# A change to a kernel

A Trainium2 kernel in raw Bass. Each change is traced through the code before it is run; then its result is given, and at the end why.

## The inputs

From the reference program:

~~~python
D_MODEL = 1024
BATCH = 1
SEQ = 256
DEPTH = 2
GRID_W = 64
CTX_LEN = 256
RET_HEADS = 4
RET_QK_HEAD = 128
RET_V_HEAD = 256
RET_QK_WIDTH = RET_HEADS * RET_QK_HEAD
RET_V_WIDTH = RET_HEADS * RET_V_HEAD
CONV_WIDTH = 1024
CONV_TAPS = 3
D_FF = 2816
CHUNK = 128
N_MOD = 9
ROPE_BASE = 10000.0
NORM_EPS = 1e-6
IN_SECTIONS = (RET_QK_WIDTH, RET_V_WIDTH, RET_QK_WIDTH, RET_V_WIDTH, CONV_WIDTH, CONV_WIDTH, CONV_WIDTH, D_MODEL, D_MODEL)
IN_WIDTH = 2 * RET_QK_WIDTH + 2 * RET_V_WIDTH + 3 * CONV_WIDTH + 2 * D_MODEL
KV_WIDTH = RET_QK_WIDTH + RET_V_WIDTH
kernel_name = "hybrid_retention_shortconv_macaron_dit"
_drawn_inputs = setup_inputs
def setup_inputs(seed: int = 0) -> dict:
    key = jax.random.key(seed)
    ks = jax.random.split(key, 20)
    def nrm(k, shape, scale=1.0):
        return jax.random.normal(k, shape, jnp.float32) * scale
    base_decay = jnp.log1p(-jnp.power(2.0, -5.0 - jnp.arange(RET_HEADS, dtype=jnp.float32)))
    return {
        "x": nrm(ks[0], (BATCH, SEQ, D_MODEL)),
        "c": nrm(ks[1], (BATCH, D_MODEL)),
        "ctx": nrm(ks[2], (BATCH, CTX_LEN, D_MODEL)),
        "c_ctx": nrm(ks[3], (D_MODEL,)),
        "norm_w": 1.0 + nrm(ks[4], (DEPTH, 3, D_MODEL), 0.05),
        "w_mod": nrm(ks[5], (DEPTH, D_MODEL, N_MOD * D_MODEL), 0.3 * D_MODEL ** -0.5),
        "b_mod": nrm(ks[6], (DEPTH, N_MOD * D_MODEL), 0.02),
        "ffn1_w_up": nrm(ks[7], (DEPTH, D_MODEL, 2 * D_FF), D_MODEL ** -0.5),
        "ffn1_w_down": nrm(ks[8], (DEPTH, D_FF, D_MODEL), D_FF ** -0.5),
        "w_in": nrm(ks[9], (DEPTH, D_MODEL, IN_WIDTH), D_MODEL ** -0.5),
        "ret_log_decay": base_decay[None, None, :] * (1.0 + nrm(ks[10], (DEPTH, 2, RET_HEADS), 0.05)),
        "conv_w": nrm(ks[11], (DEPTH, CONV_TAPS, CONV_WIDTH), CONV_TAPS ** -0.5),
        "w_ret_out": nrm(ks[12], (DEPTH, RET_V_WIDTH, D_MODEL), RET_V_WIDTH ** -0.5),
        "w_conv_out": nrm(ks[13], (DEPTH, CONV_WIDTH, D_MODEL), CONV_WIDTH ** -0.5),
        "w_out": nrm(ks[14], (DEPTH, D_MODEL, D_MODEL), D_MODEL ** -0.5),
        "ffn2_w_up": nrm(ks[15], (DEPTH, D_MODEL, 2 * D_FF), D_MODEL ** -0.5),
        "ffn2_w_down": nrm(ks[16], (DEPTH, D_FF, D_MODEL), D_FF ** -0.5),
        "final_norm_w": 1.0 + nrm(ks[17], (D_MODEL,), 0.05),
    }
def setup_inputs(seed=0):
    import zlib
    import numpy as np
    out = dict(_drawn_inputs(seed))
    spreads = {}
    factors = {'c_ctx': 3.007, 'norm_w': 2.982}
    for name, (base, spread) in spreads.items():
        noise = np.random.default_rng([zlib.crc32(name.encode()), seed]).standard_normal(out[name].shape)
        drawn = base * np.exp(spread * noise) if base else spread * noise
        out[name] = __import__('jax').numpy.asarray(drawn.astype(out[name].dtype))
    for name, factor in factors.items():
        out[name] = (out[name] * factor).astype(out[name].dtype)
    return out
~~~

## The kernel

This version passes the check below. Parts that the changes do not touch are left out, as marked.

~~~python
import math
from contextlib import ExitStack
import numpy as np
import concourse.bass as bass
from concourse import mybir
F32 = mybir.dt.float32
F32R = mybir.dt.float32r
ACT = mybir.ActivationFunctionType
ALU = mybir.AluOpType
AXX = mybir.AxisListType.X
P = 128
D = 1024
KT = D // P
NX = 256
NC = 256
DEPTH = 2
HEADS, DK, DV = 4, 128, 256
FF = 2816
JF = FF // P
# ... lines 20 to 22 left out
UW = 1024
SLOTS = 4
# ... lines 25 to 28 left out
VT_BMOD = (0, 128)
# ... lines 30 to 33 left out
CM_W = 3200
def constants():
# ... lines 36 to 41 left out
    mix = np.zeros((P, CM_W), np.float32)
# ... lines 43 to 60 left out
HALF = 256
GROUP = 256
class Acc:
    def __init__(self, bank, use):
        self.bank, self.use = bank, use
class Stage:
    def __init__(self, kind, layer, T, which=0):
        self.kind, self.layer, self.T, self.which = kind, layer, T, which
        self.segs = T // NX
        self.cols = slice(0, T)
        self.split = 0
        self.halves = []
class Plan:
# ... lines 74 to 80 stand in the diff
    def acc(self, bank):
        self.uses[bank] += 1
        return Acc(bank, self.uses[bank])
def slots_of_mods(stages):
    regions, now = [], []
    for s in stages:
        if s.kind == "up" and not (s.layer == 1 and s.which == 1):
            now += [s.u + c for c in range(4, 2 * JF) if c % 4 != 3]
        elif s.kind == "down" and s.layer == 0:
            now += [s.u + c for c in range(3 * (KT - 1)) if c % 3 != 2]
        elif s.kind == "conv" and s.layer == 0:
            now += [s.u + c for c in range(1, 24) if c % 3 != 1]
        elif s.kind == "gates" and s.layer == 0:
# ... lines 94 to 98 left out
    return regions
def plan():
    p = Plan()
# ... lines 102 to 114 stand in the diff
        last = layer == DEPTH - 1
        T2 = NX if last else NX + NC
        ffn(layer, NX + NC, 0)
        stage("k", layer, NX + NC, 4)
        stage("q", layer, T2, 4)
        stage("v", layer, NX + NC, 8)
        s = stage("ret", layer, T2, 0)
        s.nP, s.nO = (2, 1) if last else (3, 2)
        p.score += s.nP * HEADS
# ... lines 124 to 135 stand in the diff
    sec, k = 2, 0
    for region in slots_of_mods(p.stages):
        for n, u in enumerate(region):
# ... lines 139 to 146 left out
    def totals(first, count):
        for u in range(first, first + count):
# ... lines 149 to 151 left out
    for at, s in enumerate(p.stages):
        after = p.stages[at + 1] if at + 1 < len(p.stages) else None
# ... lines 154 to 160 left out
        elif s.kind in ("up", "k"):
# ... lines 162 to 191 left out
        elif s.kind in ("g", "conv", "gates"):
# ... lines 193 to 196 left out
        elif s.kind in ("down", "out"):
# ... lines 198 to 227 left out
def build(nc, x, c, ctx_in, c_ctx, norm_w, w_mod, b_mod, up1, down1, w_in, log_decay, conv_w,
          w_ret, w_conv, w_out, up2, down2, final_w, keep_in, mix_in, out):
    pl = plan()
    stages = pl.stages
    es = ExitStack()
    cursor = [1152]
    def place(name, shape, dt=F32, at=None):
        size = 4 * int(np.prod(shape[1:]))
        if at is None:
            at = cursor[0]
            cursor[0] += (size + 31) // 32 * 32
        return nc.alloc_sbuf_tensor_at(name, shape, dt, offset=at)
    H = place("H", [P, KT, 512])
    XN = place("XN", [P, KT, 2, 512], F32, cursor[0])
    Y = place("Y", [P, KT, 2, 512], F32R)
    zone = cursor[0]
    cursor[0] += 98304
    Z = place("Z", [P, JF, 2, 512], F32R, zone)
    R = place("R", [P, KT, 2, 512], F32R, zone)
    CM = place("CM", [P, CM_W], F32, zone)
    G4 = place("G4", [P, 4, 512], F32, zone + 4 * CM_W)
    PX = place("PX", [P, 2, 4, 256], F32, zone + 4 * CM_W)
    PC = place("PC", [P, 2, 2, 256], F32, zone + 4 * CM_W + 8192)
    C = place("C", [P, KT, 2, 512], F32R, zone + 32768)
    DEC = place("DEC", [P, HEADS, 4, 256], F32, zone + 32768)
    O = place("O", [P, KT, 512], F32, zone + 32768 + 16384)
    KTT = place("KTT", [P, HEADS, 512], F32, zone + 65536)
    QTT = place("QTT", [P, HEADS, 512], F32, zone + 65536 + 8192)
    V = place("V", [P, 4, HEADS * DV], F32, zone + 65536 + 16384)
    M = place("M", [P, KT, 2, 512], F32R, zone + 65536)
# ... lines 258 to 262 left out
    ADAROWS = place("ADAROWS", [P, 2, 2, GROUP], F32, zone + 83968)
    SCW = place("SCW", [P, KT, 32], F32, zone + 88064)
# ... lines 265 to 267 left out
    RAW = [place(f"RAW{s}", [P, UW]) for s in range(SLOTS)]
    HI = [place(f"HI{s}", [P, UW], F32R) for s in range(SLOTS)]
    LO = [place(f"LO{s}", [P, UW], F32R) for s in range(SLOTS)]
    TMP = place("TMP", [P, 4, 512])
    SQACC = place("SQACC", [P, 512])
    RB = place("RB", [P, 512])
    CV = place("CV", [P, 512])
    U = place("U", [P, 2, 258])
    MODACC = place("MODACC", [P, 2, UW])
# ... lines 277 to 279 left out
    ONES = place("ONES", [P, P])
    VT = place("VT", [P, 256])
    MODS = place("MODS", [P, DEPTH * SECTIONS, 2, KT])
    AMUL = place("AMUL", [P, 2, KT])
    GATE = place("GATE", [P, 2, KT])
# ... lines 285 to 290 left out
    with es:
        B = [es.enter_context(nc.psum_tensor(f"bank{i}", [P, 512], F32)) for i in range(8)]
        def sem(name):
            return es.enter_context(nc.semaphore(name))
        raw_landed = [sem(f"raw_landed{s}") for s in range(SLOTS)]
        mod_landed = [sem(f"mod_landed{s}") for s in range(2)]
        drained = [sem(f"drained{b}") for b in range(8)]
        wm_landed = [sem(f"wm_landed{b}") for b in range(16)]
# ... lines 299 to 304 stand in the diff
            sem("prod_done"), sem("ophi_done"), sem("oplo_done"), sem("mix_done"))
        sq_done, sqsum_done, ss_done, rb_done = (
            sem("sq_done"), sem("sqsum_done"), sem("ss_done"), sem("rb_done"))
        y_done, yhi_done, ylo_done, amul_done, gate_set = (
            sem("y_done"), sem("yhi_done"), sem("ylo_done"), sem("amul_done"), sem("gate_set"))
        rot_done, rope_part, rope_done = sem("rot_done"), sem("rope_part"), sem("rope_done")
        exp_done, dec_part, dec_done = sem("exp_done"), sem("dec_part"), sem("dec_done")
        score_done, ov_done, osq_done, osum_done, on_done = (
            sem("score_done"), sem("ov_done"), sem("osq_done"), sem("osum_done"), sem("on_done"))
        hss_done, hrb_done = sem("hss_done"), sem("hrb_done")
        mod_step, mod_fin, mod_sum, mods_ready = (
            sem("mod_step"), sem("mod_fin"), sem("mod_sum"), sem("mods_ready"))
# ... lines 317 to 331 left out
        def drain_wait(eng, acc):
            eng.wait_ge(drained[acc.bank], acc.use)
# ... lines 334 to 348 left out
        def _(sp):
            def load(u, src):
                if u >= SLOTS:
                    sp.wait_ge(lo_done, u - SLOTS + 1)
                dst = RAW[u % SLOTS][:, 0:unit_words(u)].rearrange("p (k n) -> p k n", k=src.shape[1])
# ... lines 354 to 362 left out
            for s in stages:
                if s.kind == "ada":
                    up_s, wu = follows(s), UP[0][0]
                    def load_mod(b):
                        g, sec, k0 = b // 4, 1 - b % 4 // 2, 4 * (b % 2)
# ... lines 368 to 390 left out
                elif s.kind == "down":
                    w = DOWN[s.which][s.layer]
                    for cc in range(s.n):
                        k0 = KT * (cc % 3)
# ... lines 395 to 413 left out
                        sp.dma_start(out[0, t * P:(t + 1) * P, :], OROWS[:, t, :]).then_inc(out_stored, 16)
                    sp.wait_ge(out_stored, 32)
# ... lines 416 to 423 stand in the diff
            def mod_total(u):
                if u in pl.totals:
# ... lines 426 to 428 left out
                    mm(B[5][:, 0:64], CK[:, CK_QS:CK_QS + P], MR[:], start=True, stop=True).then_inc(mod_sum, 1)
            def unit(s, cc, acc, X, k0=0, nk=KT, first=True, end=True):
                u = s.u + cc
                mod_total(u)
                if first:
# ... lines 434 to 441 stand in the diff
                    if h == 0:
                        bank_wait(pe, s.acc[cc])
                pe.wait_ge(lo_done, s.u + 2)
                y = KT * s.halves[h]
                for k in range(KT):
                    pe.wait_ge(yhi_done, y + k + 1)
                    for cc in range(2):
                        for w in (HI, LO):
                            mm(B[cc][:, cols], w[(s.u + cc) % SLOTS][:, k * P:(k + 1) * P], Y[:, k, 0, cols],
# ... lines 451 to 458 stand in the diff
                    between()
            def first_four(s, between=None):
                for cc in range(4):
                    mod_total(s.u + cc)
                for h, cols in enumerate(HCOLS):
                    first_pair(s, h, cols, h == 1, between if h == 0 else None)
                    for cc in (2, 3):
# ... lines 466 to 468 left out
                        for k in range(KT):
                            ins = block_mm(B[cc][:, cols], (s.u + cc) % SLOTS, k, Y, k, cols, k == 0, k == KT - 1)
# ... lines 471 to 489 left out
            for s in stages:
                T = s.T
                if s.kind == "ada":
                    up_s = follows(s)
                    def modulation(b):
# ... lines 495 to 499 left out
                        for kk in range(4):
                            ins = mm(B[acc.bank][32 * kk:32 * kk + 32, 0:GROUP], SCW[:, 4 * (b % 2) + kk, :],
# ... lines 502 to 504 left out
                    def columns(g, sec):
# ... lines 506 to 508 left out
                        for m in range(2):
                            ins = mm(B[acc.bank][:, 2 * m:2 * m + 2], ADAROWS[:, g % 2, sec, m * P:(m + 1) * P],
# ... lines 511 to 700 left out
                elif s.kind in ("down", "out"):
# ... lines 702 to 748 left out
                    else:
# ... lines 750 to 753 left out
                        for t in range(2):
                            mm(B[0][:, 2 * t:2 * t + 2], SQACC[:, t * P:(t + 1) * P], ONES[:, 0:2],
                               start=True, stop=False)
                            ins = mm(B[0][:, 2 * t:2 * t + 2], CV[:, t * P:(t + 1) * P], ONES[:, 0:2],
# ... lines 758 to 760 left out
        def _(act):
            A = nc.scalar.activation
# ... lines 763 to 783 left out
            def square(s, n, h, acc):
                cols = s.cols if h is None else HCOLS[h]
                drain_wait(act, acc)
                if n == 0:
# ... lines 788 to 790 left out
                    dst = SQACC[:, cols]
                elif n == KT - 1:
                    dst = CV[:, cols]
                else:
                    if n > 2:
                        act.wait_ge(sqsum_done, s.add[n - 2, None])
                    dst = TMP[:, n % 2, cols]
                A(dst, H[:, n, cols], ACT.Square).then_inc(sq_done, 1)
            def root(s, h):
                cols, acc = HCOLS[h], s.ss_acc[h]
                act.wait_ge(ss_done, s.halves[h] + 1)
                A(RB[:, cols], B[4][:, 0:HALF], ACT.Sqrt, bias=EPST[:, 0:1], scale=1.0 / D).then_inc(drained[acc.bank], 1)
            def y_hi(s, h, ks):
                cols = HCOLS[h]
                which = 2 * s.which if s.kind == "up" else 1
                shift = MODS[:, SECTIONS * s.layer + 3 * which, h, :]
# ... lines 807 to 812 stand in the diff
                else:
                    act.wait_ge(prod_done, product)
                A(X[:, o - s.o, 0, s.cols], TMP[:, 2 + o % 2, s.cols], ACT.Copy).then_inc(ophi_done, 1)
            def mix_load(s):
                if s.kind == "k":
                    act.wait_ge(unit_done, s.u)
                    act.dma_start(CM[:], mix_in).then_inc(mixc_landed, 16)
            for src, r in ((c[0], 0), (c_ctx, KT)):
                act.dma_start(CROWS[r:r + KT, :], src.rearrange("(r p) -> r p", p=P)).then_inc(c_landed, 16)
# ... lines 822 to 840 left out
            for s in stages:
                T, cols = s.T, s.cols
# ... lines 843 to 882 left out
                    rows_out(3, 0)
                    y0(6, 7)
                elif s.kind == "up":
# ... lines 886 to 892 stand in the diff
                            A(TMP[:, o % 2, cols], B[s.acc[cc].bank][:, cols], ACT.Silu
# ... lines 894 to 900 stand in the diff
                    for n in range(KT - s.split):
                        for part in range(pt):
# ... lines 903 to 925 left out
                elif s.kind == "k" or s.kind == "q":
                    scale = DK ** -0.5 if s.kind == "k" else 1.0
# ... lines 928 to 933 stand in the diff
                elif s.kind == "v":
                    act.wait_ge(mixc_landed, 16 * (s.layer + 1))
# ... lines 936 to 952 left out
                elif s.kind == "ret":
# ... lines 954 to 964 left out
                    def head_root(h):
                        if h:
                            act.wait_ge(on_done, s.on + 2 * h)
                        act.wait_ge(hss_done, s.hh + h + 1)
                        A(RB[:, cols], B[7][:, cols], ACT.Sqrt, bias=EPST[:, 0:1], scale=1.0 / DV
                          ).then_inc(drained[7], 1)
# ... lines 971 to 977 left out
                    head_root(3)
                elif s.kind == "g":
# ... lines 980 to 990 stand in the diff
                elif s.kind == "conv":
# ... lines 992 to 998 stand in the diff
                            A(TMP[:, n % 2, cols], B[s.acc[cc].bank][:, cols], ACT.Copy
# ... lines 1000 to 1011 stand in the diff
                            A(TMP[:, n % 2, cols], B[s.acc[cc].bank][:, cols], ACT.Sigmoid
# ... lines 1013 to 1019 stand in the diff
                            A(CV[:, cols], B[s.acc[cc].bank][:, cols], ACT.Sigmoid
                              ).then_inc(drained[s.acc[cc].bank], 1)
                    operand_hi(s, s.o + KT - 1, M, product=s.pr + KT)
                else:
                    act.wait_ge(sums_done, 1)
                    A(RT4[:], B[0][:, 0:4], ACT.Sqrt, bias=EPST[:, 0:1], scale=1.0 / D).then_inc(rt4_done, 1)
                    act.wait_ge(r4_done, 1)
                    act.wait_ge(out_turned, 2 * KT)
                    for t in range(2):
                        A(OROWS[:, t, 0:512], B[4 + 2 * t][:], ACT.Identity, scale=RT4[:, 2 * t:2 * t + 1]
                          ).then_inc(left_copied, 1)
        @block.vector
        def _(dve):
            V_ = nc.vector
# ... lines 1034 to 1054 left out
            def mod_reduce(sec):
                dve.wait_ge(mod_step, 2 * KT * (sec - 1))
                for r in range(4):
                    src = MODACC[:, r // 2, (r % 2) * 512:(r % 2 + 1) * 512]
# ... lines 1059 to 1064 left out
            def mod_store(sec):
# ... lines 1066 to 1068 left out
                for r in range(4):
                    rows = slice(32 * r, 32 * r + 32)
                    for cond in range(2):
                        ins = V_.tensor_tensor(MODS[rows, sec, cond, :], total[rows, cond, :, r],
# ... lines 1073 to 1093 left out
            def add_square(s, n, h=None):
                cols = s.cols if h is None else HCOLS[h]
                dve.wait_ge(sq_done, s.sq[n, h])
# ... lines 1097 to 1103 stand in the diff
                norm_count[0] += 1
                w = VT[:, VT_NORM + (3 * s.layer + which) * KT:VT_NORM + (3 * s.layer + which + 1) * KT]
                for cond in range(2):
                    V_.scalar_tensor_tensor(AMUL[:, cond, :], section(s.layer, 3 * which + 1)[:, cond, :], 1.0, w,
                                            ALU.add, ALU.mult).then_inc(amul_done, 1)
            def reciprocal(s, h):
                n = s.halves[h]
                drain_wait(dve, s.ss_acc[h])
                V_.reciprocal(RB[:, HCOLS[h]], RB[:, HCOLS[h]]).then_inc(rb_done, 1)
                dve.wait_ge(rb_done, n + 1)
                dve.wait_ge(amul_done, 2 * norm_count[0])
            def norm(s, h, then):
                which = 2 * s.which if s.kind == "up" else 1
# ... lines 1117 to 1132 left out
            def set_gate(s):
                sec, factor = (5, 1.0) if s.kind == "out" else (6 * s.which + 2, 0.5)
                mods_wait(SECTIONS * s.layer + sec)
                gate_count[0] += 1
                V_.tensor_scalar(GATE[:], section(s.layer, sec), factor, None, ALU.mult).then_inc(gate_set, 1)
                dve.wait_ge(gate_set, gate_count[0])
            def residual(s, n, acc, h=None, to=0):
# ... lines 1140 to 1148 stand in the diff
                                 X[:, o - s.o, 0, s.cols].bitcast(F32), ALU.subtract).then_inc(oplo_done, 1)
            V_.memset(ONES[:], 1.0).then_inc(small_set, 1)
            V_.memset(EPST[:], EPS).then_inc(small_set, 1)
            V_.memset(U[:], 0.0).then_inc(small_set, 1)
            V_.memset(SCW[:], 0.0).then_inc(small_set, 1)
            drain_wait(dve, pl.c_acc)
            dve.wait_ge(small_set, 4)
            V_.tensor_copy(SCW[:, :, 0:2], SC[:].rearrange("p c k -> p k c")).then_inc(sc_wide, 1)
            for s in stages:
                T, cols = s.T, s.cols
                if s.kind == "ada":
                    def mods0(g, sec):
                        acc = s.cols_acc[g][sec]
                        dve.wait_ge(cols_done, 2 * g + 2 - sec)
                        at = VT_BMOD[0] + KT * sec + 2 * g
# ... lines 1164 to 1241 left out
                    y0_full(6, 7)
                    y0_low(6, 7)
                elif s.kind == "up":
# ... lines 1245 to 1251 stand in the diff
                            drain_wait(dve, s.acc[cc - 1])
                            V_.tensor_tensor(TMP[:, 2 + o % 2, cols], B[s.acc[cc].bank][:, cols], TMP[:, o % 2, cols],
                                             ALU.mult).then_inc(drained[s.acc[cc].bank], 1)
                        mod_work(u)
                    operand_lo(s, s.o + JF - 1, Z)
                elif s.kind in ("down", "out"):
# ... lines 1258 to 1276 left out
                    if s.split:
# ... lines 1278 to 1282 left out
                        for h in range(2):
# ... lines 1284 to 1287 left out
                            for to in range(s.split):
                                ins = residual(s, tail + to, s.half_acc[h], h, to)
                            ins.then_inc(drained[s.half_acc[h].bank], 1)
# ... lines 1291 to 1297 left out
                        norm_scale(nx)
                        reciprocal(nx, 0)
                        norm(nx, 0, {})
# ... lines 1301 to 1306 stand in the diff
                        return ap.rearrange("p (a n) -> p a n", a=1).broadcast_to([P, 2, NX])
                    cos, sin = heads2(CM[:, CM_COS:CM_COS + NX]), heads2(CM[:, CM_SIN:CM_SIN + NX])
                    at = stages.index(s)
                    dve.wait_ge(mixc_landed, 16 * (s.layer + 1))
                    for cc in range(8):
                        step(s.u + cc)
                        if cc < 4:
                            g = cc
                            src = (KTT if g < 2 else QTT)[:, 2 * (g % 2):2 * (g % 2) + 2, 0:NX]
                            a = TMP[:, 0, :].rearrange("p (a n) -> p a n", a=2)
                            b = TMP[:, 1, :].rearrange("p (a n) -> p a n", a=2)
                            n = 4 * s.layer + g
                            if n > 0:
                                dve.wait_ge(rope_done, n)
# ... lines 1321 to 1326 stand in the diff
                            dve.wait_ge(rope_part, n + 1)
                            drain_wait(dve, s.rot[g])
                            V_.tensor_tensor(src, a, b, ALU.add).then_inc(rope_done, 1)
                        if 3 <= cc < 7:
                            h = cc - 3
                            e, dp = 4 * (HEADS * s.layer + h), 2 * (HEADS * s.layer + h)
                            for n, (g, op) in enumerate(((0, ALU.is_ge), (1, ALU.is_le))):
                                dve.wait_ge(exp_done, e + n + 1)
                                V_.scalar_tensor_tensor(G4[:, g, :], CM[:, CM_REL:CM_REL + 512], 0.0, G4[:, g, :],
                                                        op, ALU.mult).then_inc(dec_part, 1)
# ... lines 1337 to 1342 left out
                elif s.kind == "ret":
                    nP, nO = s.nP, s.nO
                    dve.wait_ge(dec_done, 2 * HEADS * (s.layer + 1))
                    def probs(h):
                        if h >= 2:
                            dve.wait_ge(ov_done, s.ov + nO * (h - 1))
                        for t in range(nP):
                            dve.wait_ge(score_done, s.score + nP * h + t + 1)
                            bank = s.sc[h, t].bank
                            dst = PX[:, h % 2, 2 * t:2 * t + 2, :] if t < 2 else PC[:, h % 2, :, :]
# ... lines 1353 to 1375 left out
                    head_sum(3)
                    head_norm(2)
                    head_norm(3)
                elif s.kind == "g":
                    for cc in range(s.n):
                        u, o = s.u + cc, s.o + cc
# ... lines 1382 to 1388 stand in the diff
                        mod_work(u)
                    operand_lo(s, s.o + KT - 1, R)
                elif s.kind == "conv":
                    dve.wait_ge(small_set, 3)
                    for cc in range(s.n):
                        n, role = cc // 3, cc % 3
# ... lines 1395 to 1411 stand in the diff
                                wcol = VT_CONV + (3 * s.layer + tap) * KT + n
                                w = VT[:, wcol:wcol + 1]
                                if tap == 0:
                                    V_.tensor_scalar(acc, src, w, None, ALU.mult).then_inc(mix_done, 1)
                                else:
                                    dve.wait_ge(mix_done, mx + tap)
                                    V_.scalar_tensor_tensor(acc, src, w, acc, ALU.mult, ALU.add
                                                            ).then_inc(mix_done, 1)
# ... lines 1420 to 1429 stand in the diff
                    for cc in range(s.n):
                        n, role = cc // 4, cc % 4
# ... lines 1432 to 1437 stand in the diff
                            dve.wait_ge(unit_done, u + 1)
                            drain_wait(dve, s.acc[cc - 2])
                            V_.tensor_tensor(TMP[:, 2 + o % 2, cols], B[bank][:, cols], TMP[:, n % 2, cols], ALU.mult
                                             ).then_inc(drained[bank], 1)
                        if role == 3:
                            dve.wait_ge(unit_done, u + 1)
                            drain_wait(dve, s.acc[cc - 2])
                            V_.tensor_tensor(CV[:, cols], B[bank][:, cols], CV[:, cols], ALU.mult
                                             ).then_inc(drained[bank], 1)
                            drain_wait(dve, s.acc[cc - 1])
                            drain_wait(dve, s.acc[cc])
                            V_.tensor_tensor(TMP[:, 2 + o % 2, cols], TMP[:, 2 + o % 2, cols], CV[:, cols], ALU.add
# ... lines 1450 to 1477 left out
~~~

## The check

Each version is built for the chip and then run in the instruction-level simulator with its race detector on. The run must end, and the outputs must be finite and agree with the reference within bounds. A version can fail by a data race, a semaphore race, a deadlock, NaN or inf, wrong values, a read of memory that it has not written, or a refusal by the build. The simulator fills memory that was never written with NaN and refuses most reads of bytes that still belong to an earlier tile.

## Change 1, to the kernel above

~~~diff
--- before.py
+++ after.py
@@ -74,7 +74,7 @@
     def __init__(self):
         self.uses = [0] * 8
         self.stages = []
-        self.u = self.o = self.pr = self.mix = self.score = self.ov = 0
+        self.u = self.o = self.pr = self.gt = self.hc = self.mix = self.score = self.ov = 0
         self.hn = self.sq = self.add = self.on = self.hh = self.splits = 0
         self.pieces, self.loads, self.totals, self.stores = {}, {}, {}, {}
         self.total_acc = {}
@@ -102,13 +102,19 @@
     def stage(kind, layer, T, units, operands=0, which=0):
         s = Stage(kind, layer, T, which)
         s.u, s.n, s.o = p.u, units, p.o
-        s.pr, s.mix, s.score, s.ov, s.on, s.hh = p.pr, p.mix, p.score, p.ov, p.on, p.hh
+        s.pr, s.gt, s.hc, s.mix, s.score, s.ov, s.on, s.hh = p.pr, p.gt, p.hc, p.mix, p.score, p.ov, p.on, p.hh
+        s.wide = kind not in ("k", "v") and T == NX
+        if s.wide and kind in ("up", "q", "g", "conv", "gates"):
+            p.hc += units
         p.u += units
         p.o += operands
         p.stages.append(s)
         return s
     def ffn(layer, T, which):
-        stage("up", layer, T, 2 * JF, JF, which)
+        s = stage("up", layer, T, 2 * JF, JF, which)
+        if s.wide:
+            p.pr += JF
+            p.gt += JF
         stage("down", layer, T, 3 * KT, 0, which)
     stage("ada", 0, 512, 0)
     for layer in range(DEPTH):
@@ -124,12 +130,16 @@
         p.ov += s.nO * HEADS
         p.on += 2 * HEADS
         p.hh += HEADS
-        stage("g", layer, T2, KT, KT)
+        s = stage("g", layer, T2, KT, KT)
         p.pr += KT
-        stage("conv", layer, T2, 3 * KT, KT)
+        p.gt += KT if s.wide else 0
+        s = stage("conv", layer, T2, 3 * KT, KT)
         p.mix += 3 * KT
-        stage("gates", layer, T2, 4 * KT, KT)
+        p.pr += KT if s.wide else 0
+        s = stage("gates", layer, T2, 4 * KT, KT)
         p.pr += KT
+        p.gt += 2 * KT if s.wide else 0
+        p.mix += 2 * KT if s.wide else 0
         stage("out", layer, T2, KT)
         ffn(layer, T2, 1)
     stage("final", DEPTH - 1, NX, 0)
@@ -299,6 +309,8 @@
         c_landed, vec_landed, keep_landed, lg_landed, mixc_landed = (
             sem("c_landed"), sem("vec_landed"), sem("keep_landed"), sem("lg_landed"), sem("mixc_landed"))
         x_landed = [sem("x_landed"), sem("ctx_landed")]
+        gate_done, half_sum, half_copied, taken = (
+            sem("gate_done"), sem("half_sum"), sem("half_copied"), sem("taken"))
         hi_done, lo_done, unit_done, half_done = (
             sem("hi_done"), sem("lo_done"), sem("unit_done"), sem("half_done"))
         prod_done, ophi_done, oplo_done, mix_done = (
@@ -416,8 +428,11 @@
         @block.tensor
         def _(pe):
             mm = nc.tensor.matmul
-            def block_mm(bank, slot, kk, X, k, cols, first, end):
+            def block_mm(bank, slot, kk, X, k, cols, first, end, wide=False):
                 hi, lo = HI[slot][:, kk * P:(kk + 1) * P], LO[slot][:, kk * P:(kk + 1) * P]
+                if wide:
+                    mm(bank[:].rearrange("p (a n) -> p a n", a=2), hi, X[:, k, :, cols], start=first, stop=False)
+                    return mm(bank[:, 0:HALF], lo, X[:, k, 0, cols], start=False, stop=end)
                 mm(bank, hi, X[:, k, 0, cols], start=first, stop=False)
                 mm(bank, hi, X[:, k, 1, cols], start=False, stop=False)
                 return mm(bank, lo, X[:, k, 0, cols], start=False, stop=end)
@@ -434,8 +449,8 @@
                     bank_wait(pe, acc)
                 pe.wait_ge(lo_done, u + 1)
                 for kk in range(nk):
-                    ins = block_mm(B[acc.bank][:, 0:s.T], u % SLOTS, kk, X, k0 + kk, s.cols,
-                                   first and kk == 0, end and kk == nk - 1)
+                    ins = block_mm(B[acc.bank] if s.wide else B[acc.bank][:, 0:s.T], u % SLOTS, kk, X, k0 + kk, s.cols,
+                                   first and kk == 0, end and kk == nk - 1, s.wide)
                 ins.then_inc(unit_done, 1)
             def first_pair(s, h, cols, end, between=None):
                 for cc in range(2):
@@ -451,8 +466,9 @@
                                start=(k == 0 and w is HI), stop=False)
                     pe.wait_ge(ylo_done, y + k + 1)
                     for cc in range(2):
-                        ins = mm(B[cc][:, cols], HI[(s.u + cc) % SLOTS][:, k * P:(k + 1) * P], Y[:, k, 1, cols],
-                                 start=False, stop=(k == KT - 1))
+                        into = B[cc][:, HALF:2 * HALF] if s.wide else B[cc][:, cols]
+                        ins = mm(into, HI[(s.u + cc) % SLOTS][:, k * P:(k + 1) * P], Y[:, k, 1, cols],
+                                 start=(s.wide and k == 0), stop=(k == KT - 1))
                         if end and k == KT - 1:
                             ins.then_inc(unit_done, 1)
                 if between:
@@ -807,6 +823,9 @@
                 for k in ks:
                     act.wait_ge(y_done, KT * s.halves[h] + k + 1)
                     A(Y[:, k, 0, cols], TMP[:, k % 4, cols], ACT.Identity, bias=shift[:, k:k + 1]).then_inc(yhi_done, 1)
+            def upper_half(s, cc, dst):
+                act.wait_ge(unit_done, s.u + cc + 1)
+                A(dst, B[s.acc[cc].bank][:, HALF:2 * HALF], ACT.Copy).then_inc(half_copied, 1)
             def operand_hi(s, o, X, acc=None, product=None):
                 if acc is not None:
                     drain_wait(act, acc)
@@ -886,7 +905,19 @@
                     for cc in range(s.n):
                         j, o = cc // 2, s.o + cc // 2
                         step(s.u + cc)
-                        if cc % 2 == 0:
+                        if cc % 2 == 0 and s.wide:
+                            if j > 1:
+                                act.wait_ge(gate_done, s.gt + j - 1)
+                            upper_half(s, cc, TMP[:, o % 2, HALF:2 * HALF])
+                            if j > 0:
+                                operand_hi(s, o - 1, Z, product=s.pr + j)
+                            drain_wait(act, s.acc[cc])
+                            A(TMP[:, o % 2, cols], TMP[:, o % 2, HALF:2 * HALF], ACT.Silu).then_inc(gate_done, 1)
+                        elif s.wide:
+                            if j > 1:
+                                act.wait_ge(prod_done, s.pr + j - 1)
+                            upper_half(s, cc, TMP[:, 2 + o % 2, HALF:2 * HALF])
+                        elif cc % 2 == 0:
                             act.wait_ge(unit_done, s.u + cc + 1)
                             if j > 1:
                                 drain_wait(act, s.acc[2 * (j - 2) + 1])
@@ -894,7 +925,10 @@
                               ).then_inc(drained[s.acc[cc].bank], 1)
                             if j > 0:
                                 operand_hi(s, o - 1, Z, s.acc[cc - 1])
-                    operand_hi(s, s.o + JF - 1, Z, s.acc[s.n - 1])
+                    if s.wide:
+                        operand_hi(s, s.o + JF - 1, Z, product=s.pr + JF)
+                    else:
+                        operand_hi(s, s.o + JF - 1, Z, s.acc[s.n - 1])
                 elif s.kind in ("down", "out"):
                     pt = 3 if s.kind == "down" else 1
                     nx = follows(s)
@@ -928,6 +962,9 @@
                     dst = KTT if s.kind == "k" else QTT
                     for cc in range(4):
                         step(s.u + cc)
+                        if s.wide:
+                            upper_half(s, cc, TMP[:, cc, HALF:2 * HALF])
+                            continue
                         act.wait_ge(unit_done, s.u + cc + 1)
                         A(dst[:, cc, cols], B[s.acc[cc].bank][:, cols], ACT.Copy, scale=scale
                           ).then_inc(drained[s.acc[cc].bank], 1)
@@ -980,11 +1017,20 @@
                     for cc in range(s.n):
                         o = s.o + cc
                         step(s.u + cc)
-                        act.wait_ge(unit_done, s.u + cc + 1)
+                        if s.wide:
+                            if cc > 1:
+                                act.wait_ge(gate_done, s.gt + cc - 1)
+                            upper_half(s, cc, TMP[:, o % 2, HALF:2 * HALF])
+                            drain_wait(act, s.acc[cc])
+                        else:
+                            act.wait_ge(unit_done, s.u + cc + 1)
                         if cc > 1:
                             act.wait_ge(prod_done, s.pr + cc - 1)
-                        A(TMP[:, o % 2, cols], B[s.acc[cc].bank][:, cols], ACT.Silu
-                          ).then_inc(drained[s.acc[cc].bank], 1)
+                        if s.wide:
+                            A(TMP[:, o % 2, cols], TMP[:, o % 2, HALF:2 * HALF], ACT.Silu).then_inc(gate_done, 1)
+                        else:
+                            A(TMP[:, o % 2, cols], B[s.acc[cc].bank][:, cols], ACT.Silu
+                              ).then_inc(drained[s.acc[cc].bank], 1)
                         if cc:
                             operand_hi(s, o - 1, R, product=s.pr + cc)
                     operand_hi(s, s.o + KT - 1, R, product=s.pr + KT)
@@ -992,7 +1038,15 @@
                     for cc in range(s.n):
                         n, role = cc // 3, cc % 3
                         step(s.u + cc)
-                        if role == 0:
+                        if s.wide:
+                            if n and role < 2:
+                                act.wait_ge(taken, n)
+                            elif n:
+                                act.wait_ge(prod_done, s.pr + n)
+                            upper_half(s, cc, TMP[:, role, HALF:2 * HALF])
+                            if role == 0 and n:
+                                operand_hi(s, s.o + n - 1, C, product=s.pr + n)
+                        elif role == 0:
                             act.wait_ge(unit_done, s.u + cc + 1)
                             if n > 1:
                                 drain_wait(act, s.acc[3 * (n - 2) + 1])
@@ -1000,12 +1054,28 @@
                               ).then_inc(drained[s.acc[cc].bank], 1)
                             if n:
                                 operand_hi(s, s.o + n - 1, C, s.acc[cc - 1])
-                    operand_hi(s, s.o + KT - 1, C, s.acc[s.n - 1])
+                    if s.wide:
+                        operand_hi(s, s.o + KT - 1, C, product=s.pr + KT)
+                    else:
+                        operand_hi(s, s.o + KT - 1, C, s.acc[s.n - 1])
                 elif s.kind == "gates":
                     for cc in range(s.n):
                         n, role = cc // 4, cc % 4
                         step(s.u + cc)
-                        if role == 0:
+                        if s.wide:
+                            if n and role < 2:
+                                act.wait_ge(gate_done, s.gt + 2 * (n - 1) + role + 1)
+                            elif n:
+                                act.wait_ge(mix_done, s.mix + 2 * (n - 1) + role - 1)
+                            upper_half(s, cc, TMP[:, role, HALF:2 * HALF])
+                        if role == 0 and s.wide:
+                            drain_wait(act, s.acc[cc])
+                            if n > 1:
+                                act.wait_ge(mix_done, s.mix + 2 * (n - 1) - 1)
+                            A(TMP[:, n % 2, cols], TMP[:, 0, HALF:2 * HALF], ACT.Sigmoid).then_inc(gate_done, 1)
+                            if n:
+                                operand_hi(s, s.o + n - 1, M, product=s.pr + n)
+                        elif role == 0:
                             act.wait_ge(unit_done, s.u + cc + 1)
                             if n > 1:
                                 drain_wait(act, s.acc[4 * (n - 2) + 2])
@@ -1013,7 +1083,12 @@
                               ).then_inc(drained[s.acc[cc].bank], 1)
                             if n:
                                 operand_hi(s, s.o + n - 1, M, product=s.pr + n)
-                        if role == 1:
+                        if role == 1 and s.wide:
+                            drain_wait(act, s.acc[cc])
+                            if n:
+                                act.wait_ge(prod_done, s.pr + n)
+                            A(CV[:, cols], TMP[:, 1, HALF:2 * HALF], ACT.Sigmoid).then_inc(gate_done, 1)
+                        elif role == 1:
                             act.wait_ge(unit_done, s.u + cc + 1)
                             if n:
                                 act.wait_ge(prod_done, s.pr + n)
@@ -1097,7 +1172,7 @@
                 if s.add[n, h] > 1:
                     dve.wait_ge(sqsum_done, s.add[n, h] - 1)
                 V_.tensor_tensor(SQACC[:, cols], SQACC[:, cols], TMP[:, n % 2, cols], ALU.add).then_inc(sqsum_done, 1)
-            norm_count, gate_count = [0], [0]
+            norm_count, gate_count, half_sums = [0], [0], [0]
             def norm_scale(s):
                 which = 2 * s.which if s.kind == "up" else 1
                 mods_wait(SECTIONS * s.layer + 3 * which + 1)
@@ -1140,9 +1215,19 @@
                 for cond in range(s.segs) if h is None else (h,):
                     cols = HCOLS[cond]
                     src = cols if h is None else HCOLS[to]
+                    if s.wide:
+                        V_.scalar_tensor_tensor(H[:, n, cols], B[acc.bank][:, HALF:2 * HALF], GATE[:, cond, n:n + 1],
+                                                H[:, n, cols], ALU.mult, ALU.add).then_inc(half_sum, 1)
+                        half_sums[0] += 1
+                        dve.wait_ge(half_sum, half_sums[0])
                     ins = V_.scalar_tensor_tensor(H[:, n, cols], B[acc.bank][:, src], GATE[:, cond, n:n + 1],
                                                   H[:, n, cols], ALU.mult, ALU.add)
                 return ins
+            def merge(s, cc, src, dst=None):
+                dve.wait_ge(half_copied, s.hc + cc + 1)
+                acc = s.acc[cc]
+                V_.tensor_tensor(src if dst is None else dst, B[acc.bank][:, 0:HALF], src, ALU.add
+                                 ).then_inc(drained[acc.bank], 1)
             def operand_lo(s, o, X):
                 dve.wait_ge(ophi_done, o + 1)
                 V_.tensor_tensor(X[:, o - s.o, 1, s.cols], TMP[:, 2 + o % 2, s.cols],
@@ -1245,7 +1330,17 @@
                     for cc in range(s.n):
                         u, o = s.u + cc, s.o + cc // 2
                         step(u)
-                        if cc % 2 == 1:
+                        if cc % 2 == 0 and s.wide:
+                            merge(s, cc, TMP[:, o % 2, HALF:2 * HALF])
+                        elif s.wide:
+                            if cc > 1:
+                                operand_lo(s, o - 1, Z)
+                            merge(s, cc, TMP[:, 2 + o % 2, HALF:2 * HALF])
+                            drain_wait(dve, s.acc[cc])
+                            dve.wait_ge(gate_done, s.gt + cc // 2 + 1)
+                            V_.tensor_tensor(TMP[:, 2 + o % 2, cols], TMP[:, 2 + o % 2, HALF:2 * HALF], TMP[:, o % 2, cols],
+                                             ALU.mult).then_inc(prod_done, 1)
+                        elif cc % 2 == 1:
                             if cc > 1:
                                 operand_lo(s, o - 1, Z)
                             dve.wait_ge(unit_done, u + 1)
@@ -1301,6 +1396,8 @@
                 elif s.kind == "k" or s.kind == "q":
                     for cc in range(4):
                         step(s.u + cc)
+                        if s.wide:
+                            merge(s, cc, TMP[:, cc, HALF:2 * HALF], QTT[:, cc, cols])
                         mod_work(s.u + cc)
                 elif s.kind == "v":
                     def heads2(ap):
@@ -1321,6 +1418,9 @@
                             dve.wait_ge(rot_done, n + 1)
                             for e in stages[at - 2 if g < 2 else at - 1].acc:
                                 drain_wait(dve, e)
+                            if g == 0 and stages[at - 1].wide:
+                                for e in stages[at - 1].acc:
+                                    drain_wait(dve, e)
                             V_.tensor_tensor(a, src, cos, ALU.mult).then_inc(rope_part, 1)
                             V_.tensor_tensor(b, B[4 + g][:].rearrange("p (a n) -> p a n", a=2), sin, ALU.mult
                                              ).then_inc(drained[4 + g], 1)
@@ -1382,7 +1482,11 @@
                         step(u)
                         if cc:
                             operand_lo(s, o - 1, R)
-                        drain_wait(dve, s.acc[cc])
+                        if s.wide:
+                            merge(s, cc, TMP[:, o % 2, HALF:2 * HALF])
+                            dve.wait_ge(gate_done, s.gt + cc + 1)
+                        else:
+                            drain_wait(dve, s.acc[cc])
                         dve.wait_ge(on_done, s.on)
                         V_.tensor_tensor(TMP[:, 2 + o % 2, cols], TMP[:, o % 2, cols], O[:, cc, cols], ALU.mult
                                          ).then_inc(prod_done, 1)
@@ -1395,17 +1499,31 @@
                         u, o, mx = s.u + cc, s.o + n, s.mix + 3 * n
                         step(u)
                         bank = s.acc[cc].bank
+                        if role == 0 and s.wide:
+                            merge(s, cc, TMP[:, 0, HALF:2 * HALF])
                         if role == 1:
-                            dve.wait_ge(unit_done, u + 1)
+                            if s.wide:
+                                merge(s, cc, TMP[:, 1, HALF:2 * HALF])
+                                drain_wait(dve, s.acc[cc])
+                            else:
+                                dve.wait_ge(unit_done, u + 1)
                             drain_wait(dve, s.acc[cc - 1])
                             if mx:
                                 dve.wait_ge(mix_done, mx)
-                            a, b = (v.rearrange("p (s n) -> p s n", s=s.segs)
-                                    for v in (TMP[:, n % 2, cols], B[bank][:, cols]))
-                            V_.tensor_tensor(U[:, 0:s.segs, 1:NX + 1], b, a, ALU.mult).then_inc(drained[bank], 1)
+                            if s.wide:
+                                V_.tensor_tensor(U[:, 0, 1:NX + 1], TMP[:, 0, HALF:2 * HALF], TMP[:, 1, HALF:2 * HALF],
+                                                 ALU.mult).then_inc(taken, 1)
+                                dve.wait_ge(taken, n + 1)
+                            else:
+                                a, b = (v.rearrange("p (s n) -> p s n", s=s.segs)
+                                        for v in (TMP[:, n % 2, cols], B[bank][:, cols]))
+                                V_.tensor_tensor(U[:, 0:s.segs, 1:NX + 1], b, a, ALU.mult).then_inc(drained[bank], 1)
                             acc = CV[:, cols].rearrange("p (s n) -> p s n", s=s.segs)
-                            drain_wait(dve, s.acc[cc])
-                            if n:
+                            if not s.wide:
+                                drain_wait(dve, s.acc[cc])
+                            if n and s.wide:
+                                dve.wait_ge(prod_done, s.pr + n)
+                            elif n:
                                 drain_wait(dve, s.acc[cc - 2])
                             for tap in range(3):
                                 src = U[:, 0:s.segs, tap:tap + NX]
@@ -1420,10 +1538,17 @@
                         if role == 2:
                             if n:
                                 operand_lo(s, o - 1, C)
-                            dve.wait_ge(unit_done, u + 1)
-                            dve.wait_ge(mix_done, mx + 3)
-                            V_.tensor_tensor(TMP[:, 2 + o % 2, cols], B[bank][:, cols], CV[:, cols], ALU.mult
-                                             ).then_inc(drained[bank], 1)
+                            if s.wide:
+                                merge(s, cc, TMP[:, 2, HALF:2 * HALF])
+                                drain_wait(dve, s.acc[cc])
+                                dve.wait_ge(mix_done, mx + 3)
+                                V_.tensor_tensor(TMP[:, 2 + o % 2, cols], TMP[:, 2, HALF:2 * HALF], CV[:, cols], ALU.mult
+                                                 ).then_inc(prod_done, 1)
+                            else:
+                                dve.wait_ge(unit_done, u + 1)
+                                dve.wait_ge(mix_done, mx + 3)
+                                V_.tensor_tensor(TMP[:, 2 + o % 2, cols], B[bank][:, cols], CV[:, cols], ALU.mult
+                                                 ).then_inc(drained[bank], 1)
                         mod_work(u)
                     operand_lo(s, s.o + KT - 1, C)
                 elif s.kind == "gates":
@@ -1432,6 +1557,24 @@
                         u, o = s.u + cc, s.o + n
                         step(u)
                         bank = s.acc[cc].bank
+                        if s.wide:
+                            merge(s, cc, TMP[:, role, HALF:2 * HALF])
+                            if role == 2:
+                                if n:
+                                    operand_lo(s, o - 1, M)
+                                drain_wait(dve, s.acc[cc])
+                                dve.wait_ge(gate_done, s.gt + 2 * n + 1)
+                                V_.tensor_tensor(TMP[:, 2 + o % 2, cols], TMP[:, 2, HALF:2 * HALF], TMP[:, n % 2, cols],
+                                                 ALU.mult).then_inc(mix_done, 1)
+                            if role == 3:
+                                drain_wait(dve, s.acc[cc])
+                                dve.wait_ge(gate_done, s.gt + 2 * n + 2)
+                                V_.tensor_tensor(CV[:, cols], TMP[:, 3, HALF:2 * HALF], CV[:, cols], ALU.mult
+                                                 ).then_inc(mix_done, 1)
+                                dve.wait_ge(mix_done, s.mix + 2 * n + 2)
+                                V_.tensor_tensor(TMP[:, 2 + o % 2, cols], TMP[:, 2 + o % 2, cols], CV[:, cols], ALU.add
+                                                 ).then_inc(prod_done, 1)
+                            continue
                         if role == 2:
                             if n:
                                 operand_lo(s, o - 1, M)
~~~

### Trace

1. Hunks in order.
- Plan gains counters `gt`, `hc`. `s.wide` is set for T == NX stages except k and v, and `pr`, `gt`, `mix` grow for wide stages.
- Four new semaphores: `gate_done`, `half_sum`, `half_copied`, `taken`.
- `block_mm` gets a wide form: one matmul over both halves of a bank, then a lo matmul into columns 0:256. `unit` passes the whole bank.
- `first_pair` sends HI x Y-lo into columns 256:512 with `start=(s.wide and k == 0)`.
- ACT: `upper_half` copies columns 256:512 of a bank to TMP. The up, q, g, conv and gates branches get wide forms.
- DVE: `residual` adds two halves in wide stages, and `merge` adds 0:256 to the copied half and increments `drained`. The up, q, v, g, conv and gates branches change.

2. Plan numbers. Wide stages with a `half_copied` count are q, g, conv, gates and up (which=1), all of layer 1. Operands in layer 0: 22 + 8 + 8 + 8 + 22 = 68. Layer 1's first up adds 22, so layer-1 g has `s.o` = 90. `pr` gains 8 at g and 8 at gates in layer 0, so layer-1 g has `s.pr` = 16. `hc` is 0 at layer-1 q and 4 at g. `gt` is 0 at g. Layer 0 and the first up of layer 1 keep T = 512, so their branches are unchanged.

3. Is the wide matmul legal? `bank[:].rearrange("p (a n) -> p a n", a=2)` is [128, 2, 256], 512 fp32, exactly one bank; the moving `X[:, k, :, cols]` is also 2 x 256. `start=first` clears the bank's bits once and writes both halves; the lo matmul then adds to 0:256 with its bits set. Each half of the wide product accumulates over k. This closes for `unit`.

4. Layer-1 q. ACT: `upper_half(s, cc, TMP[:, cc, HALF:2 * HALF])` waits `unit_done`, copies, increments `half_copied` to cc+1. DVE: `merge` waits `half_copied` >= 0+cc+1, reads the other half of the bank, writes QTT and increments `drained`. The two readers of one bank are ordered by `half_copied`. For cc = 0..3, four TMP slots are used once each, so no reuse arises. Earlier readers of TMP's upper half are the norm's; PE waited `ylo_done` before k's units, and q's `unit_done` follows those. Each acc is drained once.

5. v with q wide: does rope overwrite TMP[:, 0:2, :] while merges read it? At g == 0 the added loop waits every `drained` of `stages[at - 1]`, which is q. Merges are complete before `a` and `b` are written. Closed.

6. Layer-1 g, ACT side, per cc:
`upper_half(s, cc, TMP[:, o % 2, HALF:2 * HALF])`, then `drain_wait(act, s.acc[cc])`, then for cc > 1 the `prod_done` wait, then Silu with `gate_done`, and only then `if cc: operand_hi(s, o - 1, R, product=s.pr + cc)`.
DVE side, per cc:
`if cc: operand_lo(s, o - 1, R)`, then `merge(s, cc, ...)`, `dve.wait_ge(gate_done, s.gt + cc + 1)`, then the product.
Trip cc = 0: ACT copies, `half_copied` = 5. DVE merges (waits 4+0+1 = 5) and drains acc[0]. ACT runs Silu, `gate_done` = 1. DVE multiplies, `prod_done` = 17. ACT has issued no `operand_hi`, so `ophi_done` stands at 90.
Trip cc = 1: ACT copies, `half_copied` = 6, then waits for acc[1] to be drained. DVE first enters `operand_lo(s, 90, R)`, whose first line is `dve.wait_ge(ophi_done, o + 1)`, that is 91.

7. Can anything raise `ophi_done` to 91 before ACT passes its drain wait? Only `operand_hi` increments it in the printed lines, and for operand 90 that call is at the end of ACT's trip cc = 1, behind `drain_wait(act, s.acc[1])`. Can acc[1] be drained otherwise? In the wide branch ACT's Silu no longer carries `drained`; the one increment is inside `merge(s, 1, ...)`, which stands after the DVE's wait for 91. `drained[bank]` is compared with the use number of this accumulation, and each use is drained once, so no earlier surplus meets it. ACT waits for DVE's merge and DVE waits for ACT's operand_hi. The cycle holds on every schedule.

8. Is the same cycle in the other wide stages? In up, even cc places `operand_hi(s, o - 1, Z, ...)` before `drain_wait(act, s.acc[cc])`, so DVE's `operand_lo` at odd cc is served. Conv's ACT never waits for a drain, and its `operand_hi` is at role 0 while `operand_lo` is at role 2. Gates issues `operand_hi` at role 0, and `operand_lo` at role 2 follows. Only g closes a cycle.

9. `first_pair` in the wide up. At k = 0, HI and LO write `B[cc][:, 0:256]`. Then the matmul into 256:512 has `start=True`. The Trainium skill (PSUM) states that such a matmul clears the written bits of the whole 2 KiB bank on the quadrants it writes, not only its own columns. At k = 1, HI x Y-hi with `start=False` finds the lower half's bits clear and overwrites the k = 0 sum. Columns 0:256 would hold only k = 1..7 for the first gate and value tiles. This is a second fault. Its caller for T = 256 is left out, but the stage comes after g in any case.

10. `residual` in wide: the upper-half add increments `half_sum`, the next line waits for it, and the second add is returned to carry `drained`. H is read after it is written. Closed.

11. Ranking. The cycle in layer-1 g at cc = 1 comes before out and the wide up, and is certain. The cleared bits in `first_pair` would show only if g finished. Nothing found in q, v or the unchanged layer 0 fails earlier. The forecast is a deadlock between the scalar and vector engines.

Verdict before the run: it deadlocks (chance of passing: 2 in 100).

### Result

The version deadlocked.

~~~text
DeadlockException: Deadlock detected!
simulate(): machine quiescent with 9 timeline(s) still parked — deadlock:
  Core 0: ACT waits for DVE, DVE waits for ACT.
  Core 0: ACT is stuck at I-14940 (Activation, kernel.py:1030): drained1 (Sem107) is 68 and must be >= 69. DVE I-19023 (TensorTensor, kernel.py:1229) would add 1, but comes 1 instruction after I-19021, where DVE is stuck; 30 more instructions would add to it.
  Core 0: DVE is stuck at I-19021 (TensorTensor, kernel.py:1233): ophi_done (Sem146) is 90 and must be >= 91. ACT I-14942 (Activation, kernel.py:834) would add 1, but comes 1 instruction after I-14940, where ACT is stuck; 45 more instructions would add to it.
  Core 0: PL is stuck at I-20044 (EventSemaphore): barrier_Pool_Activation_PE_DVE_SP_gather (Sem96) is 0 and must be >= 4. ACT I-20035 (Drain, just after kernel.py:1104) would add 1, but comes 625 instructions after I-14940, where ACT is stuck; 3 more instructions would add to it.
  Core 0: PE is stuck at I-10282 (EventSemaphore, just before kernel.py:434): drained1 (Sem107) is 68 and must be >= 69. DVE I-19023 (TensorTensor, kernel.py:1229) would add 1, but comes 1 instruction after I-19021, where DVE is stuck; 30 more instructions would add to it.
  Core 0: SP is stuck at I-776 (DMACopy, kernel.py:366): lo_done (Sem142) is 3
~~~

## Trying a fix

Steps 6 and 7 found it: ACT waits at I-14940 for `drained1` 69, DVE at I-19021 for `ophi_done` 91. The wide g stage must issue `operand_hi` before its drain wait, as wide up does. Step 9's bit-clearing `start` in `first_pair` is mended too. The SP line is cut.

~~~diff
--- before.py
+++ after.py
@@ -469,5 +469,5 @@
                         into = B[cc][:, HALF:2 * HALF] if s.wide else B[cc][:, cols]
                         ins = mm(into, HI[(s.u + cc) % SLOTS][:, k * P:(k + 1) * P], Y[:, k, 1, cols],
-                                 start=(s.wide and k == 0), stop=(k == KT - 1))
+                                 start=False, stop=(k == KT - 1))
                         if end and k == KT - 1:
                             ins.then_inc(unit_done, 1)
@@ -1022,4 +1022,6 @@
                                 act.wait_ge(gate_done, s.gt + cc - 1)
                             upper_half(s, cc, TMP[:, o % 2, HALF:2 * HALF])
+                            if cc:
+                                operand_hi(s, o - 1, R, product=s.pr + cc)
                             drain_wait(act, s.acc[cc])
                         else:
@@ -1032,5 +1034,5 @@
                             A(TMP[:, o % 2, cols], B[s.acc[cc].bank][:, cols], ACT.Silu
                               ).then_inc(drained[s.acc[cc].bank], 1)
-                        if cc:
+                        if cc and not s.wide:
                             operand_hi(s, o - 1, R, product=s.pr + cc)
                     operand_hi(s, s.o + KT - 1, R, product=s.pr + KT)
~~~

For cc > 0, `operand_hi` needs only product cc - 1, whose Silu and merge belong to the previous trip, so DVE reaches `merge` and drains the bank. The `ophi_done` count stays the same. In `first_pair` the first HI matmul has cleared the whole bank's bits, so the upper half is overwritten at k = 0 and both halves accumulate. Conv, gates, residual and the wide up run for the first time; their counts close, but left-out callers remain a risk. Chance of passing: 82 in 100.

The patched version passed the check.

The run confirms the patched order and counts, and conv, gates, residual and the wide up finish with values in bounds; no chip ran it. The patch cures the cycle. The try's "must issue `operand_hi` before its drain wait" is too strong: `merge` ahead of DVE's `operand_lo` would also break it, by the printed order. Given up: ACT's Silu for cc now stands behind the hi copy of operand cc - 1. It stood behind product cc - 1 already in change 1, since it waits for `merge` for cc, which follows that product on the DVE. The `start=False` line was not tested alone.

## Why change 1 failed

The deciding rule comes from the code: a cycle closes when each engine's wait stands ahead of its own increment that the other engine needs. Before the change, ACT's Silu in `g` read the bank after `unit_done` and raised `drained` itself, so no ACT wait depended on DVE's `operand_lo` of the same trip.

A chip would hang too, since the semaphore waits belong to the program; the Trainium skill's page on debugging hangs names an unsatisfiable set of waits as a cause. No chip run is shown.

The trace in hindsight. The cause reached was the real one. Steps 6 and 7 decided it. Recounted, 22 + 8 + 8 + 8 + 22 + 22 = 90, `pr` 16 and `half_copied` 5 all hold.

Step 4's remark on the norm's readers of TMP rests on left-out lines, as does the caller in step 9. The first result does not test step 9's second fault. The patched version lacks it, because the upper half's first write needs no `start` of its own once the first HI matmul has cleared the bank's bits. What the old line gives is not run.

To carry over. When a drain moves from one engine's read to another engine's merge, list both engines' waits and increments in program order for the first trip and for a later one, where the guarded calls run too, and check that the two waits do not both stand ahead of the increment the other engine needs.
